# A change to a kernel

A Trainium2 kernel in raw Bass. Each change is traced through the code before it is run; then its result is given, and at the end why.

## The inputs

From the reference program:

~~~python
D_MODEL = 1024
BATCH = 1
SEQ = 512
DEPTH = 2
GRID_W = 64
CTX_LEN = 256
N_MIXERS = 4
MIX_CONV = 0
MIX_POOL = 1
MIX_MLA = 2
MIX_CHUNK = 3
BRANCH = D_MODEL
EPS = 1e-6
CONV_WIDTH = 31
POOL_WINDOWS = (2, 4, 8, 16)
POOL_GROUP = BRANCH // len(POOL_WINDOWS)
MLA_HEADS = D_MODEL // 128
MLA_NOPE = 128
MLA_ROPE = 64
MLA_V = 128
MLA_Q_RANK = 3 * D_MODEL // 8
MLA_KV_RANK = D_MODEL // 4
MLA_KVC = MLA_KV_RANK + MLA_ROPE
MLA_SCALE = (MLA_NOPE + MLA_ROPE) ** -0.5
ROPE_THETA = 10000.0
Q_BLOCK = 128
CHUNK = 128
CHUNK_GROUPS = 8
CHUNK_GC = BRANCH // CHUNK_GROUPS
N_MIXERS_2 = 2
FOURIER_GROUPS = 4
FOURIER_GROUP_DIM = D_MODEL // FOURIER_GROUPS
RET_HEADS = 4
RET_QK_DIM = D_MODEL // RET_HEADS
RET_V_DIM = 2 * RET_QK_DIM
RET_CHUNK = 128
ROPE_BASE = 10000.0
D_FF = -(-8 * D_MODEL // (3 * 256)) * 256
_drawn_inputs = setup_inputs
def setup_inputs(seed=0):
    out = dict(first_inputs(seed))
    for name, value in second_inputs(seed + 1).items():
        if name != "x":
            out[name + "_2"] = value
    return out
def setup_inputs(seed=0):
    import zlib
    import numpy as np
    out = dict(_drawn_inputs(seed))
    spreads = {}
    factors = {'norm_g': 3.66,
     'b_mod': 6.531,
     'cv_db': 8.0,
     'cv_ln_g': 8.0,
     'cv_ln_b': 24.666,
     'pl_scale': 6.11,
     'b_ada_2': 3.622,
     'norm_mix_g_2': 56.96,
     'norm_ffn_g_2': 7.585,
     'final_norm_g_2': 7.746,
     'b_ada_final_2': 4.284}
    for name, (base, spread) in spreads.items():
        noise = np.random.default_rng([zlib.crc32(name.encode()), seed]).standard_normal(out[name].shape)
        drawn = base * np.exp(spread * noise) if base else spread * noise
        out[name] = jnp.asarray(drawn.astype(out[name].dtype))
    for name, factor in factors.items():
        out[name] = (out[name] * factor).astype(out[name].dtype)
    return out
~~~

## The kernel

This version passes the check below. Parts that the changes do not touch are left out, as marked.

~~~python
from contextlib import ExitStack
import numpy as np
import concourse.bass as bass
from concourse import mybir
F32 = mybir.dt.float32
F32R = mybir.dt.float32r
ALU = mybir.AluOpType
ACT = mybir.ActivationFunctionType
P = 128
T = 512
D = 1024
DC = D // P
EPS = 1e-6
TAPS = 31
HALO = TAPS // 2
ROW = T + 2 * HALO
# ... lines 17 to 21 left out
DK = D // HEADS
DV = 2 * DK
# ... lines 24 to 27 left out
UNIT = 1024
# ... lines 29 to 31 left out
V_C = 0
V_BIAS = V_C + 2 * DC
V_GAIN = V_BIAS + MOD_COLS
V_DW = V_GAIN + 7 * DC
V_DB = V_DW + TAPS * DC
V_LNG = V_DB + DC
V_LNB = V_LNG + DC
# ... lines 39 to 45 stand in the diff
G_START = 4
FIRST_PLACES = 10
BY_VECTOR = 2
def due(j, first):
    upto = lambda j: 0 if j < first else min(j + 1, 2 * (j - first + 1))
    return range(upto(j - 1), upto(j))
def sums_before(m):
# ... lines 53 to 59 left out
def head_order(of):
    out = []
    for h in range(HEADS):
        out += [of("qk", h), of("v", h), of("sc", h)]
        if 0 < h < HEADS - 1:
            out.append(of("ro", h - 1))
        out += [of("g", h), of("av", h)]
    return out + [of("ro", HEADS - 2), of("ro", HEADS - 1)]
# ... lines 68 to 75 left out
R0, _ = starts(
    [("cv_ab", 16), ("cv_g", 8), ("cv_out", 8), ("pl_v", 8), ("pl_g", 8), ("pl_grp", 8), ("pl_out", 8),
     ("fr_1", 8), ("fr_2", 12), ("fr_out", 8)] + both_ffn(0, lambda n: 2 * n, 8)
    + head_order(lambda kind, h: (f"{kind}{h}", 8 if kind == "ro" else 4))
# ... lines 80 to 83 left out
Z0, _ = starts(
# ... lines 85 to 87 left out
ZH = Z0["q2"] - Z0["q1"]
# ... lines 89 to 95 left out
STATS = ["n0", "cv", "n1", "n2", "n3", "n4"] + [f"h{h}" for h in range(HEADS)] + ["n5", "n6"]
ST = {name: i for i, name in enumerate(STATS)}
# ... lines 98 to 103 left out
H0 = {n: DC * i for i, n in enumerate((0, 1, 3, 4, 5, 6))}
TW = T // 2 + 2
TAPS_FIRST = TAPS + 1 + 4 * TAPS
TAPS_LEFT = TAPS_FIRST + 2 * (TAPS - PE_TAPS)
def build_program(nc, t):
    with ExitStack() as ctx:
        sem = lambda name: ctx.enter_context(nc.semaphore(name))
        sb = lambda name, shape, dt=F32: ctx.enter_context(nc.sbuf_tensor(name, shape, dt))
        w_raw = sb("w_raw", [P, SLOTS, UNIT])
        w_hi = sb("w_hi", [P, SLOTS, UNIT], F32R)
        w_lo = sb("w_lo", [P, SLOTS, UNIT], F32R)
        x = sb("x", [P, DC, T])
        h_hi = sb("h_hi", [P, DC, T], F32R)
        h_lo = sb("h_lo", [P, DC, T], F32R)
        f_hi = sb("f_hi", [P, 8, T], F32R)
        sq = sb("sq", [P, T])
        ssum = sb("ssum", [P, T])
        diag = sb("diag", [P, T])
        rb = sb("rb", [P, T])
        ident = sb("ident", [P, P])
        ones = sb("ones", [P, P])
        vec = sb("vec", [P, V_COLS])
        c_1 = sb("c_1", [P, DC])
        c_2 = sb("c_2", [P, DC])
        mraw = sb("mraw", [P, MOD_COLS])
        mtmp = sb("mtmp", [P, SLOTS])
# ... lines 130 to 135 stand in the diff
        sign = sb("sign", [P, 2])
        sh = sb("sh", [P, DC, 2], F32R)
        sh_raw = sb("sh_raw", [P, 4 * GROUPS])
        sh_sum = sb("sh_sum", [P, 2 * GROUPS])
        def phase(*parts, above=8 * T):
            with ExitStack() as s:
                if above:
# ... lines 143 to 149 stand in the diff
            ("cv_acc", [P, DC, T], F32), ("cv_g", [P, DC, T], F32))
        _, m_buf, z_buf, s_buf, pl_v, pl_s, pl_cnt, pl_g = phase(
            ("under_pl", [P, SLOTS * UNIT], F32),
            ("m_buf", [P, 2, T], F32), ("z_buf", [P, 2, T], F32), ("s_buf", [P, 2, T], F32),
            ("pl_v", [P, 2, T + 2 * PAD], F32), ("pl_s", [P, 2, T + 2 * PAD], F32),
            ("pl_cnt", [P, len(WINDOWS), T], F32), ("pl_g", [P, DC, T], F32))
        first_place = lambda n: (
            mods_ring[:, n, :] if n < SLOTS else
            cv_acc[:].rearrange("p (s c) n -> p s (c n)", s=SLOTS)[:, n - SLOTS, :] if n < 2 * SLOTS else
            cv_y[:, (n - 2 * SLOTS + 2) * UNIT:(n - 2 * SLOTS + 3) * UNIT] if n < FIRST_PLACES else
# ... lines 160 to 162 left out
        _, _, fr_hi, fr_lo, ab_hi, ab_lo = phase(
# ... lines 164 to 166 left out
        yh, sg, _, rot, mask, qk_hi, qk_lo, v_hi, v_lo = phase(
# ... lines 168 to 170 left out
            ("v_hi", [P, 4, DV], F32R), ("v_lo", [P, 4, DV], F32R))
        table = lambda b: b[:].rearrange("p (s c) n -> p s (c n)", s=SLOTS)[:, :, 0:2 * TW]
        tab_hi, tab_lo = table(h_hi), table(h_lo)
        ps = lambda name: ctx.enter_context(nc.psum_tensor(name, [P, T], F32))
        bank = [ps(f"bank{b}") for b in range(SLOTS)]
        ps_stat, ps_bc = ps("ps_stat"), ps("ps_bc")
        fr_bank = bank + [ps_bc, ps_stat] + bank[2:]
        c_all = ctx.enter_context(nc.psum_tensor("c_all", [P, 2 * T], F32))
        raw_in = [sem(f"raw_in{s}") for s in range(SLOTS)]
        mods_in = [sem(f"mods_in{s}") for s in range(SLOTS)]
        first_in = [sem(f"first_in{n}") for n in range(FIRST_PLACES)]
        x_in = [sem(f"x_in{b}") for b in range(4)]
        vec_in, cnt_in, fr_in, rot_in, mask_in, y_out = (
            sem(n) for n in ("vec_in", "cnt_in", "fr_in", "rot_in", "mask_in", "y_out"))
        hi_done = sem("hi_done")
        lo_done = sem("lo_done")
        unit_used = sem("unit_used")
        tile_done = sem("tile_done")
        left = [sem(f"left_bank{b}") for b in range(SLOTS)]
        zeroed, const_ready, c_ready = sem("zeroed"), sem("const_ready"), sem("c_ready")
        msum_step, msum_copied = sem("msum_step"), sem("msum_copied")
        c_diag_ready, c_all_done = sem("c_diag_ready"), sem("c_all_done")
        first_sum, first_mod, x_sum = sem("first_sum"), sem("first_mod"), sem("x_sum")
        x_used, gain_ready = sem("x_used"), sem("gain_ready")
        rb_ready, xr_ready = sem("rb_ready"), sem("xr_ready")
        mod_step = sem("mod_step")
# ... lines 197 to 203 stand in the diff
            sem(n) for n in ("stat_done", "std_ready", "rstd_ready", "bc_done", "mean_done", "centered", "scaled"))
        m_ready, hh_ready, hl_ready = sem("m_ready"), sem("hh_ready"), sem("hl_ready")
        z_ready, zh_ready, zl_ready = sem("z_ready"), sem("zh_ready"), sem("zl_ready")
        halo_ready, y_ready, tap_done, ln_silu = sem("halo_ready"), sem("y_ready"), sem("tap_done"), sem("ln_silu")
# ... lines 208 to 213 stand in the diff
        def wait_unit(eng, name, n, i=0, per=SLOTS):
            eng.wait_ge(unit_used, per * i + (U0[name] + n + 1))
        def wait_left(eng, name, n, i=0, per=SLOTS):
            eng.wait_ge(left[n % SLOTS], (per // SLOTS) * i + ((R0[name] + n) // SLOTS + 1))
        def at(buf, i):
            return buf[:, i, :] if isinstance(i, int) else buf[:, bass.ds(i, 1), :].rearrange("p a n -> p (a n)")
        block = ctx.enter_context(nc.Block())
        @block.sync
        def _(sp):
            def four(name, a, first, width=UNIT, i=0, per_u=SLOTS, per_a=SLOTS, fresh=False):
                for s in range(SLOTS):
                    if not fresh:
                        sp.wait_ge(lo_done, per_u * i + (U0[name] + s + 1 - SLOTS))
                    src = a[bass.ds(per_a * i + (first + s), 1)].rearrange("a p n -> p (a n)")
                    sp.dma_start(w_raw[:, s, 0:width], src).then_inc(raw_in[s], 16)
# ... lines 229 to 231 left out
            def mods(g, i=0, per=1):
                for s in range(SLOTS):
                    if isinstance(g, int) and g == G_START:
                        sp.wait_ge(first_sum, FIRST_PLACES + s + 1)
                    else:
                        sp.wait_ge(msum_step, SLOTS * per * i + (SLOTS * (g - 1 - G_START) + s + 1))
                    src = t["w_mods"][bass.ds(SLOTS * per * i + (SLOTS * g + s), 1)].rearrange("a p n -> p (a n)")
                    sp.dma_start(mods_ring[:, s, :], src).then_inc(mods_in[s], 16)
            def first_blocks(a, b):
                for n in range(a, b):
                    if n >= FIRST_PLACES:
                        sp.wait_ge(first_sum, n - FIRST_PLACES + 1)
                    sp.dma_start(first_place(n), t["w_mods"][n]).then_inc(first_in[n % FIRST_PLACES], 16)
            sp.dma_start(vec[:], t["vectors"]).then_inc(vec_in, 16)
            for b in range(4):
                sp.dma_start(x[:, 2 * b:2 * b + 2, :], t["x_t"][:, 2 * b:2 * b + 2, :]).then_inc(x_in[b], 16)
            four("cv_ab", t["cv_ab"], 0, fresh=True)
            first_blocks(0, 2 * DC)
            four("cv_ab", t["cv_ab"], 0, i=1)
            mods(4)
# ... lines 252 to 257 stand in the diff
            four(later("cv_out", 0), t["cv_out"], 0)
            mods(6)
            four(later("cv_out", 1), t["cv_out"], SLOTS)
            mods(7)
            mods(8)
            mods(9)
            four(later("pl_v", 0), t["pl_v"], 0)
            sp.wait_ge(zl_ready, Z0["cv"] + DC)
            sp.dma_start(pl_cnt[:], t["pl_cnt"]).then_inc(cnt_in, 16)
            sp.dma_start(fr_raw, t["dft_feature"]).then_inc(fr_in, 16)
# ... lines 268 to 290 left out
            def ffn(layer, g):
                first_in = 0
                for p, n in enumerate(PARTS):
                    with sp.Fori(0, n // 2) as i:
# ... lines 295 to 301 left out
                    with sp.Fori(0, 2) as i:
# ... lines 303 to 310 left out
            def mask_load(h):
                sp.dma_start(mask[:], t["decay"][bass.ds(h, 1)].rearrange("a p n -> p (a n)")).then_inc(mask_in, 16)
            sp.wait_ge(zl_ready, Z0["f02"] + PARTS[2])
            sp.dma_start(rot[:], t["rotary"]).then_inc(rot_in, 16)
# ... lines 315 to 319 left out
            sp.wait_ge(zl_ready, Z0["p0"] + 4)
            mask_load(1)
            four("v1", t["ret"], 20)
            with sp.Fori(0, HEADS - 2) as h:
# ... lines 324 to 326 left out
                sp.wait_ge(zl_ready, ZH * h + (Z0["p1"] + 4))
# ... lines 328 to 330 left out
            for n in (HEADS - 2, HEADS - 1):
                four(f"ro{n}", t["ret"], 16 * n + 12)
            ffn(1, g)
            for c in range(DC):
                sp.wait_ge(out_ready, c + 1)
                sp.dma_start(t["y_t"][:, c, :], x[:, c, :]).then_inc(y_out, 16)
            sp.wait_ge(y_out, 16 * DC)
        @block.gpsimd
        def _(pool):
# ... lines 340 to 348 left out
            def lo_part(u, s):
                pool.wait_ge(hi_done, u + 1)
                pool.tensor_tensor(w_lo[:, s, :], w_raw[:, s, :], w_hi[:, s, :].bitcast(F32),
# ... lines 352 to 357 left out
            pool.wait_ge(hl_ready, DC)
            rows = cv_y[:].rearrange("p (c n) -> p c n", c=DC)
            pool.memset(rows[:, :, 0:HALO], 0.0)
            pool.memset(rows[:, :, HALO + T:ROW], 0.0).then_inc(halo_ready, 1)
# ... lines 362 to 413 left out
        def _(act):
            def refill(name, s, i=0, per=SLOTS):
                u = U0[name] + s + SLOTS
                if u >= N_UNITS:
                    return
                act.wait_ge(raw_in[u % SLOTS], 16 * (per // SLOTS) * i + 16 * (u // SLOTS + 1))
                act.wait_ge(unit_used, per * i + (u + 1 - SLOTS))
                act.activation(w_hi[:, u % SLOTS, :], w_raw[:, u % SLOTS, :], ACT.Copy).then_inc(hi_done, 1)
            def square(stat, c, src, i=0, per=0):
                if SS0[stat] + c:
                    act.wait_ge(sum_step, per * i + (SS0[stat] + c))
                if c == 0 and ST[stat]:
                    act.wait_ge(stat_done, i + ST[stat])
                act.activation(sq[:], src, ACT.Square).then_inc(sq_ready, 1)
            def load_table(function):
                act.activation(spare[:], eps[:], function)
            def std(stat, n):
                act.wait_ge(stat_done, stat + 1)
                act.wait_ge(const_ready, 1)
                act.activation(stdev[:], ps_stat[:, 0:4], ACT.Sqrt, bias=eps[:], scale=1.0 / n).then_inc(std_ready, 1)
            def norm(n):
                for c in range(DC):
                    act.wait_ge(m_ready, H0[n] + c + 1)
                    act.activation(h_hi[:, c, :], m_buf[:, c % 2, :], ACT.Identity,
                                   bias=mod[:, SHIFT[n] + c:SHIFT[n] + c + 1]).then_inc(hh_ready, 1)
            def hi(dst, q):
                act.activation(dst, z_buf[:, q, :], ACT.Copy).then_inc(zh_ready, 1)
# ... lines 441 to 479 left out
            def first_hi(u):
                act.wait_ge(raw_in[u], 16)
                act.activation(w_hi[:, u, :], w_raw[:, u, :], ACT.Copy).then_inc(hi_done, 1)
            def first_h(c):
                bias = mod[:, c:c + 1]
                if c < BY_VECTOR:
                    act.wait_ge(first_mod, 2 * c + 2)
                    act.wait_ge(m_ready, c + 1)
                    act.activation(h_hi[:, c, :], m_buf[:, c % 2, :], ACT.Identity, bias=bias).then_inc(hh_ready, 1)
# ... lines 489 to 492 left out
                act.wait_ge(hl_ready, max(c - 1, 1))
                act.activation(m[:], cv_g[:, c, :], ACT.Identity, bias=bias, scale=aff[:, c:c + 1]).then_inc(m_ready, 1)
                act.wait_ge(m_ready, c + 1)
                act.activation(h_hi[:, c, :], m[:], ACT.Copy).then_inc(hh_ready, 1)
# ... lines 497 to 507 left out
            def ab(i):
                for q in range(2):
# ... lines 510 to 512 left out
                    act.activation(cv_g[:, 2 * q, :], bank[2 * q][:], ACT.Copy).then_inc(left[2 * q], 1)
                    refill("cv_ab", 2 * q, i)
                    wait_unit(act, "cv_ab", 2 * q + 1, i)
                    act.activation(cv_g[:, 2 * q + 1, :], bank[2 * q + 1][:], ACT.Sigmoid).then_inc(left[2 * q + 1], 1)
# ... lines 517 to 528 left out
            def gate_tile(j):
                wait_unit(act, "cv_g", j)
                act.activation(cv_g[:, j, :], bank[j % SLOTS][:], ACT.Silu).then_inc(left[j % SLOTS], 1)
# ... lines 532 to 549 left out
            for c in range(DC + 1):
                if c in (2, 5):
                    gate_tile(SLOTS + 2 + c // 3)
                if c < DC:
                    act.wait_ge(scaled, c + 1)
# ... lines 555 to 562 left out
            for j in range(DC):
# ... lines 564 to 568 left out
                act.activation(pl_v[:, j % 2, PAD:PAD + T], bank[j % SLOTS][:], ACT.Copy).then_inc(left[j % SLOTS], 1)
# ... lines 570 to 572 left out
            for j in range(DC):
                wait_unit(act, "pl_g", j)
                act.activation(pl_g[:, j, :], bank[j % SLOTS][:], ACT.Silu).then_inc(left[j % SLOTS], 1)
# ... lines 576 to 590 left out
            act.wait_ge(rstd_ready, ST["n2"] + 1)
# ... lines 592 to 595 left out
            for k in range(GROUPS):
# ... lines 597 to 602 left out
                u = bank[3 * k % SLOTS]
# ... lines 604 to 611 left out
                n = bank[(3 * k + 1) % SLOTS]
# ... lines 613 to 619 left out
                refill("fr_2", k)
            out("fr_out", "n3")
            std(ST["n3"], D)
            norm(3)
            def ffn(layer, stat):
                for p, n in enumerate(PARTS):
                    name = f"in{layer}{p}"
                    with act.Fori(0, n // 2) as i:
                        for q in range(2):
                            wait_unit(act, name, 2 * q, i)
                            act.wait_ge(left[2 * q + 1], i + R0[name] // SLOTS)
                            act.activation(s_buf[:, q, :], bank[2 * q][:], ACT.Silu).then_inc(left[2 * q], 1)
                            refill(name, 2 * q, i)
# ... lines 633 to 635 left out
                            refill(name, 2 * q + 1, i)
                    out(f"out{layer}{p}", stat if p == len(PARTS) - 1 else None)
            ffn(0, "n4")
            std(ST["n4"], D)
            norm(4)
            def v_and_scores(h, n, first_refill):
                for s in range(first_refill if n else 3, 3):
                    refill(f"v{n}", s, h, UH)
                for j in range(4):
                    if j < 3:
                        act.wait_ge(v_done, 3 * h + (3 * n + j + 1))
                    else:
                        for s in range(first_refill, 3 if n == 0 else first_refill):
                            refill(f"v{n}", s, h, UH)
                        wait_unit(act, f"v{n}", 3, h, UH)
                    act.activation(v_hi[:, j, :], bank[j][:], ACT.Copy).then_inc(vh_ready, 1)
                refill(f"v{n}", 3, h, UH)
# ... lines 653 to 655 left out
            def gate_silu(name, s, h=0):
                wait_unit(act, name, s, h, UH)
                act.activation(sg[:, s, :], bank[s][:], ACT.Silu).then_inc(left[s], 1)
                refill(name, s, h, UH)
            def copy_result(h, n):
                for j in range(4):
                    act.wait_ge(tile_done, 8 * h + (TD_HEAD + 8 * n + 4 + j + 1))
                    act.activation(yh[:, j, :], bank[j][:], ACT.Copy).then_inc(left[j], 1)
# ... lines 664 to 667 left out
            for s in range(SLOTS):
                refill("qk0", s)
# ... lines 670 to 673 left out
            def middle(h, n):
# ... lines 675 to 677 left out
                refill(f"qk{n + 1}", 0, h, UH)
                head_squares(h, n)
                refill(f"qk{n + 1}", 1, h, UH)
                for half in range(2):
# ... lines 682 to 684 left out
                    if half == 0:
                        refill(f"qk{n + 1}", 2, h, UH)
                        std(h + ST[f"h{n}"], DV)
                        refill(f"qk{n + 1}", 3, h, UH)
                refill(f"v{n + 1}", 0, h, UH)
                refill(f"v{n + 1}", 1, h, UH)
# ... lines 691 to 694 left out
            middle(0, 0)
            with act.Fori(0, HEADS - 2) as h:
                for s in range(SLOTS):
                    refill("ro0", s, h, UH)
                middle(h, 1)
            h = HEADS - 1
# ... lines 701 to 714 stand in the diff
            for j in range(DC):
                wait_left(act, name, j)
                square("n5", j, x[:, j, :])
                if j % 2:
                    refill(name, j // 2)
            std(ST["n5"], D)
            norm(5)
            ffn(1, "n6")
            std(ST["n6"], D)
            for c in range(DC):
                act.wait_ge(m_ready, H0[6] + c + 1)
# ... lines 726 to 728 left out
        def _(v):
# ... lines 730 to 759 left out
            def scaled_lo(dst_hi, dst_lo, stat, chunks):
                for c in chunks:
# ... lines 762 to 764 left out
            def inverse(stat):
                v.wait_ge(std_ready, stat + 1)
                v.reciprocal(rstd[:], stdev[:]).then_inc(rstd_ready, 1)
            def norm(n, stat, lo=True):
                if STATS[stat] not in AHEAD:
                    prepare(n)
                inverse(stat)
                v.wait_ge(aff_ready, n)
                v.wait_ge(bc_done, SPREAD[STATS[stat]] + 1)
                for c in range(DC + 1):
                    if c < DC:
                        if c >= 2:
                            v.wait_ge(hl_ready if lo else out_ready, (H0[n] if lo else 0) + c - 1)
                        v.scalar_tensor_tensor(m_buf[:, c % 2, :], x[:, c, :], aff[:, c:c + 1], ps_bc[:],
                                               ALU.mult, ALU.mult).then_inc(m_ready, 1)
                    if c and lo:
                        v.wait_ge(hh_ready, H0[n] + c)
                        v.scalar_tensor_tensor(h_lo[:, c - 1, :], m_buf[:, (c - 1) % 2, :],
                                               mod[:, SHIFT[n] + c - 1:SHIFT[n] + c],
                                               h_hi[:, c - 1, :].bitcast(F32), ALU.add,
                                               ALU.subtract).then_inc(hl_ready, 1)
# ... lines 786 to 804 left out
            def z_free(z, i=0, per=0):
                if not isinstance(i, int) or per * i + z >= 2:
                    v.wait_ge(zl_ready, per * i + (z - 1))
            def lo(dst, hi, z, q, i=0, per=0):
                v.wait_ge(zh_ready, per * i + (z + 1))
                v.tensor_tensor(dst, z_buf[:, q, :], hi, ALU.subtract).then_inc(zl_ready, 1)
            def out(name, n, stat, per_unit=1, g=None, upto=2, ahead=None, first=0, shift=None):
                for j in range(DC):
                    if g is not None and j < upto:
# ... lines 814 to 820 stand in the diff
                        add_square(stat, j)
                    if ahead is not None:
                        if j == first and shift:
                            shift_lo(int(stat[1]), shift)
                        scaled_lo(*ahead, stat, due(j, first))
            def first_sums(c):
# ... lines 827 to 836 left out
            def first_lo(c):
                v.wait_ge(hh_ready, c + 1)
                h = h_hi[:, c, :].bitcast(F32)
                if c < BY_VECTOR:
                    v.scalar_tensor_tensor(h_lo[:, c, :], m_buf[:, c % 2, :], mod[:, c:c + 1], h, ALU.add,
                                           ALU.subtract).then_inc(hl_ready, 1)
                else:
                    v.tensor_tensor(h_lo[:, c, :], (ps_stat, ps_bc)[c % 2][:], h, ALU.subtract).then_inc(hl_ready, 1)
# ... lines 845 to 855 left out
            inverse(ST["n0"])
# ... lines 857 to 869 left out
            def first_tap(q, c, k, bias=True):
                y, weight = cv_y[:, c * ROW + k:c * ROW + k + T], vec[:, V_DW + DC * k + c:V_DW + DC * k + c + 1]
# ... lines 872 to 876 left out
            def later_tap(q, c, k, out=None):
                if isinstance(k, int):
                    y, weight = cv_y[:, c * ROW + k:c * ROW + k + T], vec[:, V_DW + DC * k + c:V_DW + DC * k + c + 1]
                else:
                    y, weight = cv_y[:, bass.ds(k + c * ROW, T)], vec[:, bass.ds(DC * k + (V_DW + c), 1)]
# ... lines 882 to 896 left out
            for chunks in DVE_CHUNKS[1:]:
                first = PE_TAPS if chunks == DVE_CHUNKS[-1] else 0
                last = TAPS - 1
                v.wait_ge(y_ready, chunks[-1] + 1)
                for q, c in enumerate(chunks):
                    v.wait_ge(tap_done, done + (q - 1 if done > TAPS + 1 else 0))
                    first_tap(q, c, first)
                with v.Fori(first + 1, last) as k:
                    for q, c in enumerate(chunks):
                        v.wait_ge(tap_done, 2 * k + (done + q + 1 - 2 * (first + 1)))
                        later_tap(q, c, k)
                for q, c in enumerate(chunks):
# ... lines 909 to 912 left out
            v.wait_ge(pe_taps, 1)
            for q, c in enumerate(DVE_CHUNKS[-1]):
                v.wait_ge(tap_done, done + q - 1)
                v.tensor_tensor(cv_acc[:, c, :], bank[q][:], cv_acc[:, c, :], ALU.add).then_inc(tap_done, 1)
# ... lines 917 to 932 left out
            for c in range(DC + 2):
                if c < DC:
                    v.tensor_tensor(cv_acc[:, c, :], cv_acc[:, c, :], ps_bc[:], ALU.mult).then_inc(scaled, 1)
# ... lines 936 to 953 left out
            v.wait_ge(hh_ready, 2 * DC)
            v.wait_ge(hl_ready, 2 * DC)
# ... lines 956 to 1006 left out
            v.wait_ge(rstd_ready, ST["n2"] + 1)
# ... lines 1008 to 1020 left out
            for k in range(GROUPS):
                v.wait_ge(tile_done, 8 + 3 * k + 3)
                wait_left(v, "fr_2", 3 * k)
                for q in range(2):
                    z_free(Z0["fr"] + 2 * k + q)
                    done = (z_ready, left[(3 * k + 2) % SLOTS])[q]
                    both_halves(q, bank[(3 * k + 2) % SLOTS]).then_inc(done, 1)
# ... lines 1028 to 1058 left out
            def rotary(half, h, n):
                b0, b1 = bank[2 * half], bank[2 * half + 1]
                z0 = Z0["qk0"] + 2 * half if n == 0 else Z0[f"{'qk'[half]}{n}"]
# ... lines 1062 to 1085 left out
            def head_rest(h, n):
                for j in range(4):
                    v.wait_ge(vh_ready, 4 * h + (4 * n + j + 1))
                    v.tensor_tensor(v_lo[:, j, :], bank[j][:], v_hi[:, j, :].bitcast(F32),
                                    ALU.subtract).then_inc(left[j], 1)
                v.wait_ge(mask_in, 16 * h + 16 * (n + 1))
                for j in range(5):
                    if j < 4:
                        v.wait_ge(tile_done, 8 * h + (TD_HEAD + 8 * n + j + 1))
                        z_free(Z0[f"p{n}"] + j, h, ZH)
                        v.tensor_tensor(z_buf[:, j % 2, :], bank[j][:], mask[:, (3 - j) * P:(3 - j) * P + T],
                                        ALU.mult).then_inc(left[j], 1)
                    if j:
                        m = j - 1
                        lo(f_lo[:, 4 + m, :], f_hi[:, 4 + m, :].bitcast(F32), Z0[f"p{n}"] + m, m % 2, h, ZH)
            def head_add(h, n, tiles=range(DC)):
                for j in tiles:
                    wait_unit(v, f"ro{n}", j // 2, h, UH)
                    v.scalar_tensor_tensor(x[:, j, :], bank[j % SLOTS][:], gate(4, j), x[:, j, :],
                                           ALU.mult, ALU.add).then_inc(left[j % SLOTS], 1)
# ... lines 1106 to 1114 left out
            def head_center(h, n):
                v.wait_ge(mean_done, h + (n + 2))
                for j in range(4):
                    v.scalar_tensor_tensor(yh[:, j, :], ps_bc[:], -1.0 / DV, yh[:, j, :],
# ... lines 1119 to 1122 left out
            def head_gate(h, n):
                for j in range(4):
                    wait_left(v, f"g{n}", j, h, RH)
                    v.tensor_tensor(yh[:, j, :], yh[:, j, :], sg[:, j, :], ALU.mult).then_inc(scaled, 1)
            def head_result(h, n, y_hi, y_lo):
                z0 = Z0[f"y{n}"]
                v.wait_ge(bc_done, h + (SPREAD[f"h{n}"] + 1))
                for j in range(5):
                    if j < 4:
                        v.wait_ge(scaled, 4 * h + (DC + 4 * n + j + 1))
# ... lines 1133 to 1142 left out
            def middle(h, n):
# ... lines 1144 to 1147 left out
                inverse(h + ST[f"h{n}"])
# ... lines 1149 to 1152 left out
            middle(0, 0)
            with v.Fori(0, HEADS - 2) as h:
                head_add(h, 0)
                middle(h, 1)
            h = HEADS - 1
            head_sum(0, h)
            head_center(0, h)
# ... lines 1160 to 1170 stand in the diff
            norm(6, ST["n6"], lo=False)
        @block.tensor
        def _(pe):
            def three(out, w_h, w_l, m_h, m_l, start, stop):
                pe.matmul(out, w_h, m_h, start=start, stop=False)
                pe.matmul(out, w_h, m_l, start=False, stop=False)
                return pe.matmul(out, w_l, m_h, start=False, stop=stop)
# ... lines 1178 to 1182 left out
                pe.wait_ge(lo_done, per * i + (U0[name] + n + 1))
            def tile(s, k, a_hi, a_lo, chunks, offset=0):
                w = slice((offset + k) * P, (offset + k + 1) * P)
                return three(bank[s][:], w_hi[:, s, w], w_lo[:, s, w], a_hi[:, k, :], a_lo[:, k, :],
                             k == 0, k == chunks - 1)
            def four_tiles(name, first, a_hi, a_lo, chunks=DC, i=0, ready=None, together=SLOTS, upto=None):
# ... lines 1189 to 1213 stand in the diff
            def columns(src, start, stop):
                for j in range(4):
                    last = pe.matmul(ps_stat[:, j:j + 1], src[:, j * P:(j + 1) * P], ones[:, 0:1],
                                     start=start and j == 0, stop=stop and j == 3)
                return last
            def stat(name, i=0, per=0):
# ... lines 1220 to 1227 left out
                keep_busy(BUSY["std"], ps_bc)
# ... lines 1229 to 1237 left out
            def out(name, a_hi, a_lo, ready, together=SLOTS):
                four_tiles(name, 0, a_hi, a_lo, ready=ready, together=together)
                four_tiles(name, SLOTS, a_hi, a_lo)
# ... lines 1241 to 1252 left out
            pe.wait_ge(vec_in, 16)
            keep_busy(BUSY["std"], bank[0])
            spread(ST["n0"])
            keep_busy(BUSY["first norm"], bank[0])
            four_tiles("cv_ab", 0, h_hi, h_lo, ready=h_part(0), upto=DC - 2)
            with pe.Fori(1, 4) as i:
# ... lines 1259 to 1269 stand in the diff
            pe.wait_ge(tap_done, TAPS_FIRST)
            for c in (0, 2, 3, 4, 5, 1, 6, 7):
                if c == 1:
                    pe.wait_ge(pool_tap, TAPS)
                if c >= 6:
                    pe.wait_ge(tap_done, TAPS_LEFT + c - 5)
                last = pe.matmul(bank[2][:], ones[:], cv_acc[:, c, :], start=c == 0, stop=c == DC - 1)
# ... lines 1277 to 1280 left out
            between = {5: lambda: pair_columns(0), 8: lambda: pair_columns(1), 11: lambda: pair_columns(2),
                       14: lambda: pair_columns(3), 19: lambda: spread(ST["cv"])}
            for s in range(SLOTS):
# ... lines 1284 to 1287 left out
                for k in range(DC):
                    last = tile(s, k, h_hi, h_lo, DC)
                    if k == DC - 1:
                        last.then_inc(unit_used, 1)
                    if DC * s + k + 1 in between:
                        between[DC * s + k + 1]()
            out("cv_out", f_hi, f_lo, z_part("cv"), together=2)
            stat("n1")
            spread(ST["n1"])
            keep_busy(BUSY["norm"], ps_stat)
            for name in ("pl_v", "pl_g"):
                for b in range(2):
                    four_tiles(name, SLOTS * b, h_hi, h_lo, ready=h_part(1) if (name, b) == ("pl_v", 0) else None)
# ... lines 1301 to 1303 left out
            for k in range(GROUPS):
                unit_ready("pl_grp", k)
                for d in range(2):
                    bank_ready("pl_grp", 2 * k + d)
                    for c in range(2):
                        w = slice(c * GD + d * P, c * GD + (d + 1) * P)
                        pe.wait_ge(zl_ready, Z0["pv"] + 2 * k + c + 1)
                        last = three(bank[(2 * k + d) % SLOTS][:], w_hi[:, k, w], w_lo[:, k, w],
                                     f_hi[:, 2 * k + c, :], f_lo[:, 2 * k + c, :], c == 0, c == 1)
                last.then_inc(unit_used, 1)
            out("pl_out", h_hi, h_lo, z_part("pg"), together=2)
            pe.wait_ge(fr_const_lo, 1)
            pe.wait_ge(sh_lo, SH[2])
            for cols, at_ in ((slice(0, P), ps_bc[:, 0:2 * GROUPS]), (slice(P, P + 1), ps_bc[0:1, 2 * GROUPS:4 * GROUPS])):
                for c in range(2):
                    m = pe.matmul(at_, fr_hi[:, c, cols], sh[:, c::2, :], start=c == 0, stop=False)
                    if cols.start == c == 0:
                        m.then_inc(unit_used, SLOTS)
                    last = pe.matmul(at_, fr_lo[:, c, cols], sh[:, c::2, :], start=False, stop=c == 1)
            last.then_inc(sh_done, 1)
            for k in range(DC):
                pe.wait_ge(xa_lo, XA0["n2"] + k + 1)
                gg, c = k % 4 // 2, k % 2
                for tok in range(4):
# ... lines 1328 to 1332 left out
                    if k == 4 and tok == 1:
                        pe.wait_ge(std_ready, ST["n2"] + 1)
                    cols = slice(tok * P, (tok + 1) * P)
# ... lines 1336 to 1343 left out
            for k in range(GROUPS):
# ... lines 1345 to 1347 left out
                for part in range(3):
                    n = 3 * k + part
                    bank_ready("fr_2", n)
                    rows = bank[n % SLOTS][0:1, 0:TW] if part == 1 else bank[n % SLOTS][:, 0:TW]
                    c = k * GD + (0, P, P)[part]
                    cols = slice(c, c + 1) if part == 1 else slice(c, c + P)
                    for s in range(4):
                        slot, at_ = (2 if part == 2 else 0) + s // 2, slice((s % 2) * TW, (s % 2 + 1) * TW)
# ... lines 1356 to 1358 left out
            out("fr_out", f_hi, f_lo, z_part("fr"), together=2)
            stat("n3")
            spread(ST["n3"])
            keep_busy(BUSY["norm"], ps_stat)
            def ffn(layer, n):
                for p, chunks in enumerate(PARTS):
                    name = f"in{layer}{p}"
                    if p == 0:
                        four_tiles(name, 0, h_hi, h_lo, ready=h_part(n))
                    with pe.Fori(1 if p == 0 else 0, chunks // 2) as i:
                        four_tiles(name, 0, h_hi, h_lo, i=i)
                    four_tiles(f"out{layer}{p}", 0, f_hi, f_lo, chunks, ready=z_part(f"f{layer}{p}"),
                               together=2)
                    four_tiles(f"out{layer}{p}", SLOTS, f_hi, f_lo, chunks)
            ffn(0, 3)
            stat("n4")
            spread(ST["n4"])
            keep_busy(BUSY["norm"], ps_stat)
            SSH = SS0["h1"] - SS0["h0"]
            def qk_units(h, n, units):
                for s in units:
# ... lines 1380 to 1383 left out
                    last.then_inc(unit_used, 1)
            def v_units(h, n, units):
                for u in units:
                    unit_ready(f"v{n}", u, h, UH)
                    for tok in range(4):
                        if u == 0:
                            bank_ready(f"v{n}", tok, h, RH)
                        for kk in range(2):
                            k, cols = 2 * u + kk, slice(tok * P, (tok + 1) * P)
                            last = three(bank[tok][:], h_hi[:, k, cols], h_lo[:, k, cols],
                                         w_hi[:, u, kk * DV:(kk + 1) * DV], w_lo[:, u, kk * DV:(kk + 1) * DV],
# ... lines 1395 to 1397 left out
                    last.then_inc(unit_used, 1)
            def first_v():
                for toks, units in (((0, 1), (0, 1)), ((0, 1), (2, 3)), ((2,), range(SLOTS)), ((3,), range(SLOTS))):
                    for tok in toks:
                        if units[0] == 0:
                            bank_ready("v0", tok)
                        for u in units:
                            if tok == 0:
                                unit_ready("v0", u)
                            for k in (2 * u, 2 * u + 1):
                                cols, w = slice(tok * P, (tok + 1) * P), slice(k % 2 * DV, (k % 2 + 1) * DV)
                                last = three(bank[tok][:], h_hi[:, k, cols], h_lo[:, k, cols], w_hi[:, u, w],
                                             w_lo[:, u, w], k == 0, k == DC - 1)
                            if tok == 3:
                                last.then_inc(unit_used, 1)
                        if tok < 3 and units[-1] == SLOTS - 1:
                            last.then_inc(v_done, 1)
            def scores(h, n):
                z = Z0["qk0"] + 4 if n == 0 else Z0[f"k{n}"] + 2
                pe.wait_ge(zl_ready, ZH * h + z)
                for j in range(4):
                    bank_ready(f"sc{n}", j, h, RH)
                    cols = slice(j * P, (j + 1) * P)
                    for c in range(2):
                        last = three(bank[j][:], qk_hi[:, 2 + c, cols], qk_lo[:, 2 + c, cols],
                                     qk_hi[:, c, :], qk_lo[:, c, :], c == 0, c == 1)
                    last.then_inc(tile_done, 1)
            def project_unit(h, n, u, y_hi, y_lo, tiles=(0, 1)):
                unit_ready(f"ro{n}", u, h, UH)
                for d in tiles:
                    bank_ready(f"ro{n}", 2 * u + d, h, RH)
                    for k in range(4):
                        w = slice((4 * d + k) * P, (4 * d + k + 1) * P)
                        last = three(bank[(2 * u + d) % SLOTS][:], w_hi[:, u, w], w_lo[:, u, w], y_hi[:, k, :],
# ... lines 1432 to 1437 stand in the diff
                    return three(bank[(2 * u + d) % SLOTS][:], w_hi[:, u, w], w_lo[:, u, w], y_hi[:, k, :],
                                 y_lo[:, k, :], k == 0, k == 3)
                for k in range(4):
                    pe.wait_ge(zl_ready, ZH * h + (Z0[f"y{n}"] + k + 1))
                    for u in range(2):
                        if k == 0:
                            unit_ready(f"ro{n}", u, h, UH)
                        for d in range(2):
                            if k == 0:
                                bank_ready(f"ro{n}", 2 * u + d, h, RH)
                            last = share(u, d, k)
                        if k == 3:
                            last.then_inc(unit_used, 1)
                for u in range(2, SLOTS):
                    project_unit(h, n, u, y_hi, y_lo)
            def gate(h, n, units=range(SLOTS)):
                for s in units:
# ... lines 1455 to 1458 left out
                    last.then_inc(unit_used, 1)
            def result(h, n):
                pe.wait_ge(zl_ready, ZH * h + (Z0[f"p{n}"] + 4))
                for j in range(4):
                    bank_ready(f"av{n}", j, h, RH)
                    cols = slice(j * P, (j + 1) * P)
                    for s in range(4):
                        last = three(bank[j][:], v_hi[:, s, cols], v_lo[:, s, cols], f_hi[:, 4 + s, :],
                                     f_lo[:, 4 + s, :], s == 0, s == 3)
                    last.then_inc(tile_done, 1)
            four_tiles("qk0", 0, h_hi, h_lo, ready=h_part(4))
            first_v()
            scores(0, 0)
            def middle(h, n):
# ... lines 1473 to 1479 left out
                spread(h + ST[f"h{n}"])
# ... lines 1481 to 1489 left out
            third = lambda u, tiles=(0, 1): project_unit(0, h - 1, u, f_hi, f_lo, tiles)
# ... lines 1491 to 1496 left out
            spread(ST[f"h{h}"])
            third(3)
            for u in range(SLOTS):
                if u == 0:
                    unit_ready(f"ro{h}", 0)
                    for k in range(4):
                        pe.wait_ge(zl_ready, Z0[f"y{h}"] + k + 1)
                        for d in range(2):
                            if k == 0:
                                bank_ready(f"ro{h}", d)
# ... lines 1507 to 1515 stand in the diff
            ffn(1, 5)
            stat("n6")
            spread(ST["n6"])
TD_HEAD = 8 + 3 * GROUPS
def tiles_of(w):
    k, n = w.shape
    return w.reshape(k // P, P, n // P, P).transpose(2, 1, 0, 3).reshape(n // P, P, k)
def columns(v):
    return v.reshape(-1, P).T
def layout(a):
    out = {}
    out["x_t"] = a["x"][0].T.reshape(DC, P, T).transpose(1, 0, 2)
    gains = [a["norm_g"][0], a["norm_g"][1], a["norm_mix_g_2"][0], a["norm_ffn_g_2"][0],
             a["norm_mix_g_2"][1], a["norm_ffn_g_2"][1], a["final_norm_g_2"]]
    biases = [a["b_mod"].reshape(-1), a["b_ada_2"].reshape(-1), a["b_ada_final_2"]]
    out["vectors"] = np.concatenate(
        [columns(v) for v in [a["c"][0], a["c_2"][0], *biases, *gains, a["cv_dw"][0].reshape(-1), a["cv_db"][0],
                              a["cv_ln_g"][0], a["cv_ln_b"][0], a["pl_scale"][0]]], axis=1)
    mods = [w for w in (*a["w_mod"], *a["w_ada_2"], a["w_ada_final_2"])]
    w = np.concatenate(mods, axis=1).T.reshape(-1, P, D)
    first = w[:2 * DC].reshape(2, DC, P, D).transpose(1, 0, 2, 3).reshape(-1, P, D)
    out["w_mods"] = np.concatenate([first, w[2 * DC:]])
    cv = tiles_of(a["cv_w_in"][0])
    out["cv_ab"] = cv[:2 * DC].reshape(2, DC, P, D).transpose(1, 0, 2, 3).reshape(2 * DC, P, D)
    out["cv_g"] = cv[2 * DC:]
    taps = a["cv_dw"][0][:PE_TAPS].reshape(PE_TAPS, DC, P)
# ... lines 1542 to 1548 stand in the diff
    out["pl_grp"] = a["pl_w_grp"][0].reshape(GROUPS, 2, P, GD).transpose(0, 2, 1, 3).reshape(GROUPS, P, 2 * GD)
    out["pl_out"] = tiles_of(a["pl_w_out"][0])
    order = np.concatenate([np.r_[g * GD:g * GD + P, g * GD + P, g * GD + GD - 1:g * GD + P:-1]
                            for g in range(GROUPS)])
    out["fr_out"] = tiles_of(a["w_fourier_out_2"][0][order])
    for layer in range(2):
        gate_up = tiles_of(a["w_ffn_in_2"][layer])
        out[f"ff_in{layer}"] = gate_up.reshape(2, FC, P, D).transpose(1, 0, 2, 3).reshape(2 * FC, P, D)
# ... lines 1557 to 1561 left out
    for h in range(HEADS):
        q, k = (tiles_of(w_in[:, o + h * DK:o + (h + 1) * DK]) for o in (0, HEADS * DK))
        v = w_in[:, 2 * HEADS * DK + h * DV:2 * HEADS * DK + (h + 1) * DV]
        v = v.reshape(4, 2, P, DV).transpose(0, 2, 1, 3).reshape(4, P, 2 * DV)
        g0 = 2 * HEADS * DK + HEADS * DV + h * DV
        o = tiles_of(w_out[h * DV:(h + 1) * DV])
        ret += [q, k, v, tiles_of(w_in[:, g0:g0 + DV]),
                o.reshape(4, 2, P, DV).transpose(0, 2, 1, 3).reshape(4, P, 2 * DV)]
    out["ret"] = np.concatenate(ret)
    return out
def tables():
# ... lines 1573 to 1577 left out
    out["dft_feature"] = (feature * ortho).reshape(2, P, GD).transpose(1, 0, 2)
    s, tt = np.arange(T)[:, None], np.arange(TW)[None, :]
    both = np.concatenate([np.cos(angle(s, tt, T)), np.sin(angle(s, tt, T))])
    out["dft_token"] = both.reshape(4, 2, P, TW).transpose(0, 2, 1, 3).reshape(4, P, 2 * TW)
# ... lines 1582 to 1594 left out
def kernel(**inputs):
# ... lines 1596 to 1604 left out
    return np.ascontiguousarray(y.transpose(1, 0, 2).reshape(D, T).T[None])
~~~

## The check

Each version is built for the chip and then run in the instruction-level simulator with its race detector on. The run must end, and the outputs must be finite and agree with the reference within bounds. A version can fail by a data race, a semaphore race, a deadlock, NaN or inf, wrong values, a read of memory that it has not written, or a refusal by the build. The simulator fills memory that was never written with NaN and refuses most reads of bytes that still belong to an earlier tile. The race detector takes semaphore waits and drains, with what follows from them, as order. Queue order serves between TensorE's matmuls and transposes, except in the row-tile case below; on another engine it does not order a compute instruction's write after an earlier compute instruction's read, whatever the distance. It also counts as data races, when nothing orders them, two engines on one PSUM bank and 32-partition quadrant, reads included; two matmuls from different row tiles of one tiling mode into one bank and quadrant; and two Pool instructions in which different Q7 cores both read or both write the same 16 partitions, the cores being counted from each operand's start partition. A wait on an engine's compute instruction covers its earlier compute instructions. Most reads of SBUF or PSUM bytes last written under another tensor's name are refused, padding included.

## Change 1, to the kernel above

~~~diff
--- before.py
+++ after.py
@@ -39,7 +39,8 @@
 V_POOL = V_LNB + DC
 V_COLS = V_POOL + DC
 DVE_CHUNKS = ((0,), (2, 3), (4, 5), (6, 7))
-PE_TAPS = 16
+PE_TAPS = 18
+TAPS_APART = 16
 ACT_TAPS = 13
 BUSY = {"std": 1, "norm": 2, "conv": 6, "squares": 3, "layer norm": 4, "first norm": 4}
 SHIFT = [3 * DC * n for n in range(7)]
@@ -130,6 +131,7 @@
         mod = sb("mod", [P, MOD_COLS])
         aff = sb("aff", [P, DC])
         stdev = sb("stdev", [P, 4])
+        dg_rest = sb("dg_rest", [P, 2, (PE_TAPS - TAPS_APART) * P])
         rstd = sb("rstd", [P, 4])
         eps = sb("eps", [P, 1])
         spare = sb("spare", [P, 1])
@@ -143,7 +145,7 @@
                     s.enter_context(nc.sbuf_tensor(f"above_{parts[0][0]}", [P, above], F32))
                 return [s.enter_context(nc.sbuf_tensor(n, shape, dt)) for n, shape, dt in parts]
         f_lo, = phase(("f_lo", [P, 8, T], F32R), above=0)
-        cv_dg, = phase(("cv_dg", [P, 2, PE_TAPS, P], F32), above=0)
+        cv_dg, = phase(("cv_dg", [P, 2, TAPS_APART, P], F32), above=0)
         mods_ring, = phase(("mods_ring", [P, SLOTS, UNIT], F32))
         _, cv_y, cv_acc, cv_g = phase(
             ("under_cv", [P, SLOTS * UNIT], F32), ("cv_y", [P, DC * ROW], F32),
@@ -197,7 +199,7 @@
         sq_ready, sum_step, sq_used = sem("sq_ready"), sem("sum_step"), sem("sq_used")
         pair_sum = sem("pair_sum")
         pool_tap = sem("pool_tap")
-        dg_in, pe_taps = sem("dg_in"), sem("pe_taps")
+        dg_in, dg_rest_in, pe_taps = sem("dg_in"), sem("dg_rest_in"), sem("pe_taps")
         product_ready = sem("product_ready")
         v_done = sem("v_done")
         stat_done, std_ready, rstd_ready, bc_done, mean_done, centered, scaled = (
@@ -208,6 +210,7 @@
         win_step, fr_const, fr_const_lo, ab_ready, vh_ready, rot_step = (
             sem(n) for n in ("win_step", "fr_const", "fr_const_lo", "ab_ready", "vh_ready", "rot_step"))
         out_ready = sem("out_ready")
+        first_half = sem("first_half")
         aff_ready, xa_hi, xa_lo, xa_used = sem("aff_ready"), sem("xa_hi"), sem("xa_lo"), sem("xa_used")
         sh_hi, sh_lo, sh_done, sh_copied, sh_ready = (
             sem(n) for n in ("sh_hi", "sh_lo", "sh_done", "sh_copied", "sh_ready"))
@@ -252,6 +255,7 @@
             with sp.Fori(2, 4) as i:
                 four("cv_ab", t["cv_ab"], 0, i=i)
             sp.dma_start(cv_dg[:], t["cv_dg"]).then_inc(dg_in, 16)
+            sp.dma_start(dg_rest[:], t["cv_dg_rest"]).then_inc(dg_rest_in, 16)
             mods(5)
             for b in range(2):
                 four(later("cv_g", b), t["cv_g"], SLOTS * b)
@@ -701,14 +705,17 @@
             for s in range(SLOTS):
                 gate_silu(f"g{h}", s)
             copy_result(0, h)
+            load_table(ACT.Sqrt)
+            refill(f"ro{h - 1}", 0)
             head_squares(0, h)
-            refill(f"ro{h - 1}", 0)
+            std(ST[f"h{h}"], DV)
+            act.wait_ge(scaled, 4 * h + (DC + 3))
             refill(f"ro{h - 1}", 1)
-            std(ST[f"h{h}"], DV)
-            refill(f"ro{h - 1}", 2)
             for j in range(4):
                 act.wait_ge(z_ready, ZR0[f"y{h}"] + j + 1)
                 hi(v_hi[:, j, :], j % 2)
+                if j == 1:
+                    refill(f"ro{h - 1}", 2)
             refill(f"ro{h - 1}", 3)
             name = f"ro{HEADS - 1}"
             load_table(ACT.Sqrt)
@@ -814,7 +821,10 @@
                         sum_mods(g + j)
                     if ahead is not None and j == first and stat != "n2":
                         prepare(int(stat[1]))
-                    wait_unit(v, name, j // per_unit)
+                    if per_unit == 2 and j % 2 == 0:
+                        v.wait_ge(first_half, j // 2 + 1)
+                    else:
+                        wait_unit(v, name, j // per_unit)
                     v.scalar_tensor_tensor(x[:, j, :], bank[j % SLOTS][:], gate(n, j), x[:, j, :],
                                            ALU.mult, ALU.add).then_inc(left[j % SLOTS], 1)
                     if stat is not None and j < (DC if ahead else DC - 1):
@@ -1160,11 +1170,11 @@
             head_add(0, h - 1, (0, 1))
             head_sum_squares(0, h)
             head_add(0, h - 1, (2, 3))
+            inverse(ST[f"h{h}"])
             head_gate(0, h)
-            inverse(ST[f"h{h}"])
-            head_add(0, h - 1, (4, 5))
+            head_add(0, h - 1, (4,))
             head_result(0, h, v_hi, v_lo)
-            head_add(0, h - 1, (6, 7))
+            head_add(0, h - 1, (5, 6, 7))
             out(f"ro{h}", 4, "n5", per_unit=2)
             norm(5, ST["n5"])
             ffn(1, 5, "n6")
@@ -1189,25 +1199,31 @@
                 done = (upto or chunks // 2) if ready else 0
                 for s0 in range(0, SLOTS, together):
                     for k in range(done):
-                        ready(k)
+                        w = slice(k * P, (k + 1) * P)
+                        ready[0](k)
                         for s in range(s0, s0 + together):
                             if k == 0:
                                 unit_ready(name, first + s, i)
                                 bank_ready(name, first + s, i)
-                            tile(s, k, a_hi, a_lo, chunks)
+                            pe.matmul(bank[s][:], w_hi[:, s, w], a_hi[:, k, :], start=k == 0, stop=False)
+                            pe.matmul(bank[s][:], w_lo[:, s, w], a_hi[:, k, :], start=False, stop=False)
+                        ready[1](k)
+                        for s in range(s0, s0 + together):
+                            pe.matmul(bank[s][:], w_hi[:, s, w], a_lo[:, k, :], start=False, stop=k == chunks - 1)
                 for s in range(SLOTS):
                     if not ready:
                         unit_ready(name, first + s, i)
                         bank_ready(name, first + s, i)
                     for k in range(done, chunks):
                         if ready and s == 0:
-                            ready(k)
+                            ready[0](k)
+                            ready[1](k)
                         last = tile(s, k, a_hi, a_lo, chunks)
                     last.then_inc(unit_used, 1)
             def h_part(n):
-                return lambda k: pe.wait_ge(hl_ready, H0[n] + k + 1)
+                return (lambda k: pe.wait_ge(hh_ready, H0[n] + k + 1)), (lambda k: pe.wait_ge(hl_ready, H0[n] + k + 1))
             def z_part(name):
-                return lambda k: pe.wait_ge(zl_ready, Z0[name] + k + 1)
+                return (lambda k: pe.wait_ge(zh_ready, Z0[name] + k + 1)), (lambda k: pe.wait_ge(zl_ready, Z0[name] + k + 1))
             def keep_busy(n, out):
                 for _ in range(n):
                     pe.matmul(out[:], ones[:], vec[:, 0:T], start=True, stop=True)
@@ -1259,11 +1275,14 @@
                 four_tiles("cv_ab", 0, h_hi, h_lo, i=i)
             four_tiles("cv_g", 0, h_hi, h_lo)
             pe.wait_ge(dg_in, 16)
+            pe.wait_ge(dg_rest_in, 16)
             for q, c in enumerate(DVE_CHUNKS[-1]):
                 pe.wait_ge(y_ready, c + 1)
                 bank_ready("cv_g", SLOTS + q)
                 for k in range(PE_TAPS):
-                    last = pe.matmul(bank[q][:], cv_dg[:, q, k, :], cv_y[:, c * ROW + k:c * ROW + k + T],
+                    w = (cv_dg[:, q, k, :] if k < TAPS_APART else
+                         dg_rest[:, q, (k - TAPS_APART) * P:(k - TAPS_APART + 1) * P])
+                    last = pe.matmul(bank[q][:], w, cv_y[:, c * ROW + k:c * ROW + k + T],
                                      start=k == 0, stop=k == PE_TAPS - 1)
             last.then_inc(pe_taps, 1)
             bank_ready("cv_g", SLOTS + 2)
@@ -1432,6 +1451,7 @@
                                      y_lo[:, k, :], k == 0, k == 3)
                 if tiles[-1] == 1:
                     last.then_inc(unit_used, 1)
+                return last
             def project(h, n, y_hi, y_lo):
                 def share(u, d, k):
                     w = slice((4 * d + k) * P, (4 * d + k + 1) * P)
@@ -1507,9 +1527,11 @@
                             w = slice((4 * d + k) * P, (4 * d + k + 1) * P)
                             last = three(bank[d][:], w_hi[:, 0, w], w_lo[:, 0, w], v_hi[:, k, :], v_lo[:, k, :],
                                          k == 0, k == 3)
-                    last.then_inc(unit_used, 1)
+                            if k == 3:
+                                last.then_inc((first_half, unit_used)[d], 1)
                 else:
-                    project_unit(0, h, u, v_hi, v_lo)
+                    project_unit(0, h, u, v_hi, v_lo, (0,)).then_inc(first_half, 1)
+                    project_unit(0, h, u, v_hi, v_lo, (1,))
             stat("n5")
             spread(ST["n5"])
             keep_busy(BUSY["norm"], ps_stat)
@@ -1542,7 +1564,8 @@
     dg = np.zeros((P, 2, PE_TAPS, P), np.float32)
     for q, c in enumerate(DVE_CHUNKS[-1]):
         dg[np.arange(P), q, :, np.arange(P)] = taps[:, c].T
-    out["cv_dg"] = dg
+    out["cv_dg"] = dg[:, :, :TAPS_APART]
+    out["cv_dg_rest"] = dg[:, :, TAPS_APART:].reshape(P, 2, -1)
     out["cv_out"] = tiles_of(a["cv_w_out"][0])
     pl = tiles_of(a["pl_w_in"][0])
     out["pl_v"], out["pl_g"] = pl[:DC], pl[DC:]
~~~

### Trace

1. Hunks in order.
   - PE_TAPS goes from 16 to 18, and TAPS_APART = 16 is new.
   - New SBUF tensor `dg_rest` [P, 2, 256]. `cv_dg` is fixed at 16 taps.
   - New semaphores `dg_rest_in` and `first_half`.
   - SP loads `dg_rest`.
   - The ACT tail of head 3 is reordered (table load, refills, std, a wait on `scaled`).
   - Vector `out` waits on `first_half` for even tiles.
   - The Vector tail moves `inverse` and tile 5.
   - `four_tiles` splits hi and lo matmuls. `h_part` and `z_part` return pairs on `hh_ready`/`hl_ready` and `zh_ready`/`zl_ready`.
   - The conv matmuls take two taps from `dg_rest`.
   - `project_unit` returns `last`, and the ro3 units signal each half.
   - The host splits `dg`.

2. Space. `cv_dg` stays 2·16·128·4 = 16384 bytes, the size of `f_lo`, and every other phase reserves 8·512·4 = 16384 above it. `dg_rest` adds 2·256·4 = 2048.
   - Fixed tensors: w_raw, w_hi, w_lo, x, h_hi, h_lo and f_hi make 114688. sq, ssum, diag and rb add 8192. ident and ones add 1024.
   - `vec`, with MOD_COLS = 160, has 16+160+56+248+32 = 512 columns, 2048 bytes.
   - c_1 and c_2 add 64, mraw and mod 1280. The rest, padded to 32 bytes each, is mtmp 32, aff 32, five small ones 160, sh 64, sh_raw 64, sh_sum 32. Sum 127680; with `dg_rest` 129728.
   - The conv phase is 16384 + 16384 + 17344 + 16384 + 16384 = 82880.
   - Total 212608. The Trainium skill's SBUF page gives about 208 KiB usable, so only a few hundred bytes remain. The pool phase comes to less. The sizes of the fr and head phases are partly left out, so their totals cannot be formed.

3. Who writes `dg_rest` before its read? `sp.dma_start(dg_rest[:], t["cv_dg_rest"])` fills [P, 2, 256]. The host gives `dg[:, :, 16:].reshape(P, 2, -1)`, which is (P, 2, 256). PE waits `dg_rest_in` ≥ 16 for its one DMA. Tap 16 reads columns 0:128 and tap 17 reads 128:256. The largest window of cv_y is c·542+17 to c·542+529, inside the row. The tensor is nobody else's memory, so the load needs no wait.

4. Do the tap counts follow? TAPS_FIRST = 31+1+124 = 156; TAPS_LEFT = 156 + 2·13 = 182. For chunks (6, 7), Vector starts at `first = PE_TAPS` = 18 and runs Fori 19..29, then tap 30: 13 taps per chunk, 26 increments. In the loop at k = 19, q = 0 the wait is 38 + done + 1 − 38 = done + 1, and at k = 29 it is done + 21. PE covers taps 0..17, so each tap is applied once. The final adds raise 182 to 183 and 184, which is what `TAPS_LEFT + c - 5` asks for c = 6 and 7.

5. `four_tiles`: does the split keep the sums? For k = 0, s = 0: w_hi·a_hi starts, w_lo·a_hi adds, then after `ready[1](0)` w_hi·a_lo adds. The same three products run as in `three`. With done = 4 and chunks = 8, k = 7 lies in the later loop, which waits both semaphores at s = 0 and stops there. The four groups are in different banks, so one start does not clear another's bits (the Trainium skill's PSUM page makes the cleared region per bank).

6. Is the hi operand written when `hh_ready` or `zh_ready` reaches the count? `norm` on ACT writes h_hi chunk c and increments `hh_ready`; Vector's own wait before using that chunk is `hh_ready, H0[n] + c` with c−1 as the chunk, the same number PE uses. `lo` waits `zh_ready, z + 1` before it increments `zl_ready`, so indices agree, for the cv chunks too since later absolute indices count them. The cv writer itself is left out. The moved waits could have been guarding PSUM or weights: `bank_ready` and `unit_ready` still precede the k = 0 matmuls, and `lo_done` follows `hi_done`, so w_hi and w_lo are both ready. Before each call ends every lo wait is still met.

7. `first_half`. PE u = 0 at k = 3 signals `first_half` on d = 0 and `unit_used` on d = 1. For u = 1..3, tiles (0,) skip the `tiles[-1] == 1` increment and signal `first_half`; tiles (1,) signal `unit_used`. Vector waits 1, 2, 3, 4 for j = 0, 2, 4, 6 and `wait_unit` for odd j. While Vector reads bank 0, PE writes bank 1; bank 0 is rewritten for tile 4 only after `left[0]`. Counts match.

8. ACT tail for a cycle, h = 3. `refill("ro2", 0)` needs PE's ro2 unit 0. Vector adds tiles 0 and 1, needing the same unit, before `head_sum_squares`, so PE must already do it before the statistic. `std` needs `stat_done`, which follows the squares. `scaled` ≥ 12+8+3 = 23: earlier increments are 8 + 12 = 20, so three gates of head 3 suffice. Those follow `inverse`, which follows `std`; ACT has issued `std` by then.

9. `refill("ro2", 2)` after hi 1 needs ro2 unit 2. Vector's `head_add(4)` needs it before `head_result`, and it does not depend on ro3. Refill order stays 0, 1, 2, 3, so `hi_done` counts hold. A question remains: could Pool wait on that `hi_done` before something `head_result` needs? Pool's tail is left out, so it cannot be closed on printed lines.

10. Vector tail. Tile 5 is added after `head_result`. PE's ro3 tile 1 waits `left[1]`, and nothing in `head_result` waits on ro3, so no cycle forms. Per-bank order of `left` is unchanged. `inverse` writes rstd after head 2's `bc_done`, which Vector waited for. `head_gate` writes yh after the square sums have waited for ACT's reads. The added table load writes `spare` only, from `eps` already written.

11. No fault is established. The riskiest access is PE reading hi parts before the lo parts exist, closed by `zh_ready`/`hh_ready` with matching indices. The margin of a few hundred bytes and Pool's unseen order remain as risks. The forecast is a pass.

Verdict before the run: it passes the check (chance of passing: 77 in 100).

### Result

The version passed the check. It also gave the right result on a Trainium2 chip.

## Why change 1 passed

A near version failed with a data race:

~~~text
RaceCondition: Single-core race (core 0)
WRITE(dg_rest) without proper synchronization with prior op WRITE(cv_dg) that updates dg_in to 16, but this WRITE only waited on dg_in >= 0. Both are SDMA packets (numbered per (queue, engine) ring, over the whole run, in the order their producers registered them): prior is packets on HWDGE queue of SP (qSPDynamicHW) engines 0,1,2,3,4,5,6,7,8,9,10,11,12,13,14,15 (#41 on engine 0); current is packets on HWDGE queue of SP (qSPDynamicHW) engines 0,1,2,3,4,5,6,7,8,9,10,11,12,13,14,15 (#42 on engine 0): same ring (engine 0), but no packet from #41 up to (not including) #42 carries DMB or WB, and a  [cut]
[cut]
~~~

From that version to this one:

~~~diff
--- before.py
+++ after.py
@@ -132,4 +132,5 @@
         aff = sb("aff", [P, DC])
         stdev = sb("stdev", [P, 4])
+        dg_rest = sb("dg_rest", [P, 2, (PE_TAPS - TAPS_APART) * P])
         rstd = sb("rstd", [P, 4])
         eps = sb("eps", [P, 1])
@@ -146,5 +147,4 @@
         f_lo, = phase(("f_lo", [P, 8, T], F32R), above=0)
         cv_dg, = phase(("cv_dg", [P, 2, TAPS_APART, P], F32), above=0)
-        dg_rest = sb("dg_rest", [P, 2, (PE_TAPS - TAPS_APART) * P])
         mods_ring, = phase(("mods_ring", [P, SLOTS, UNIT], F32))
         _, cv_y, cv_acc, cv_g = phase(
~~~

The place that could most easily break is where `dg_rest` is allocated. `phase` enters its tensors inside `with ExitStack() as s` and releases them on return, so `cv_dg` takes the bytes of `f_lo`; a phase with the default `above` keeps a 16384-byte spacer over them, and its own tensors start past it. `dg_rest` is made by `sb`, which lives in `ctx`, so it stays private only if it is declared before the first `phase` call. Here it stands right after `stdev`, with the fixed tensors.

The near version declared it between `cv_dg, = phase(...)` and `mods_ring, = phase(...)`. `cv_dg` was already released, so its bytes were free for `dg_rest`. The message shows that the two share bytes (if `dg_rest` begins where `cv_dg` does, its 2048 bytes are the first four 512-byte taps of q = 0): `WRITE(dg_rest)` is unordered against `WRITE(cv_dg)`, two back-to-back SP loads, the second having "only waited on dg_in >= 0". PE's waits on `dg_in` and `dg_rest_in` come too late to order them.

The deciding rule is the code's scoping. The Trainium skill's DMA page adds that one queue or engine does not order two DMAs' writes, as the message says of the same ring. With disjoint bytes, no order between the two loads is needed. The near version's result on a chip is not run.

The other risk, PE reading hi parts early, is closed by `hh_ready` and `zh_ready` waits at the same indices as the lo waits.

The trace in hindsight. The forecast was right. Step 3 decided it: "The tensor is nobody else's memory" is true, but it does not cite the declaration beside `stdev`, ahead of every `phase` call, which is the reason. Step 2 counts `dg_rest` among the fixed tensors, and its sums recount: 129728 + 82880 = 212608, a few hundred bytes below the page's about 208 KiB.



Step 9 left open Pool's unseen tail, and the run's end settles that no cycle arose there. The build also settles the phase totals that step 2 could not form. Step 10's "the square sums have waited for ACT's reads" rested on left-out lines, as did the cv writer in step 6; the clean race check supports both.

To carry over. When a new long-lived tensor is added beside scoped allocations that release and reuse space, check whether it is declared before the first released scope; declared after one, it can share bytes with a tensor still in use, and the writes of two DMA loads on one queue are not ordered by the queue.
